# A change to a kernel

A Trainium2 kernel in raw Bass. Each change is traced through the code before it is run; then its result is given, and at the end why.

## The inputs

From the reference program:

~~~python
D_MODEL = 1024
BATCH = 1
SEQ = 128
DEPTH = 2
DEC_BATCH = 1
DEC_SEQ = 512
PAST_LEN = 128
GRID_W = 64
HEAD_DIM = 64
FNET_GROUPS = 8
FNET_GROUP_DIM = 64
FNET_WIDTH = FNET_GROUPS * FNET_GROUP_DIM
CONV_WIDTH = 512
CONV_K = 31
ATTN_HEADS = 8
ATTN_KV_HEADS = 2
ATTN_GROUP = ATTN_HEADS // ATTN_KV_HEADS
ATTN_Q = ATTN_HEADS * HEAD_DIM
ATTN_KV = ATTN_KV_HEADS * HEAD_DIM
WIN_HEADS = 8
WIN_KV_HEADS = 2
WIN_GROUP = WIN_HEADS // WIN_KV_HEADS
WIN_Q = WIN_HEADS * HEAD_DIM
WIN_KV = WIN_KV_HEADS * HEAD_DIM
WINDOW = 128
Q_BLOCK = 128
ROPE_THETA = 10000.0
N_BRANCH = 4
IN_SIZES = (FNET_WIDTH, 2 * CONV_WIDTH, ATTN_Q, ATTN_KV, ATTN_KV, WIN_Q, WIN_KV, WIN_KV, N_BRANCH * D_MODEL)
IN_COLS = sum(IN_SIZES)
N_KEYS = 128
N_EXPERTS = N_KEYS * N_KEYS
PEER_HEADS = 8
PEER_QDIM = 256
PEER_HALF = PEER_QDIM // 2
PEER_TOPK = 16
PEER_CHUNK = 128
EPS = 1e-6
NEG_INF = -1e30
kernel_name = "hybrid_diffusion_prefix_peer_step"
~~~

The reference program's inputs, by name, type and shape:

~~~text
x_prompt: float32 [1, 128, 1024]
x_sample: float32 [1, 512, 1024]
cache_attn_k: float32 [1, 2, 128, 2, 64]
cache_attn_v: float32 [1, 2, 128, 2, 64]
cache_win_k: float32 [1, 2, 128, 2, 64]
cache_win_v: float32 [1, 2, 128, 2, 64]
c: float32 [1, 1024]
c_ctx: float32 [1024]
norm1_g: float32 [2, 1024]
norm2_g: float32 [2, 1024]
w_ada: float32 [2, 1024, 6144]
b_ada: float32 [2, 6144]
w_in: float32 [2, 1024, 7168]
b_gate: float32 [2, 4, 1024]
w_fourier_out: float32 [2, 512, 1024]
conv_dw: float32 [2, 31, 512]
conv_b: float32 [2, 512]
conv_ln_g: float32 [2, 512]
conv_ln_b: float32 [2, 512]
w_conv_out: float32 [2, 512, 1024]
q_norm_g: float32 [2, 64]
k_norm_g: float32 [2, 64]
w_attn_out: float32 [2, 512, 1024]
win_sink: float32 [2, 8]
w_win_out: float32 [2, 512, 1024]
w_out: float32 [2, 1024, 1024]
w_peer_q: float32 [2, 1024, 2048]
peer_subkeys: float32 [2, 2, 128, 128]
peer_u: float32 [2, 16384, 1024]
peer_v: float32 [2, 16384, 1024]
final_norm_g: float32 [1024]
~~~

## The kernel

This version passes the check below. Parts that the changes do not touch are left out, as marked.

~~~python
from contextlib import ExitStack
import numpy as np
import concourse.bass as bass
from concourse import mybir
F32 = mybir.dt.float32
I32 = mybir.dt.int32
U32 = mybir.dt.uint32
ALU = mybir.AluOpType
ACT = mybir.ActivationFunctionType
AX = mybir.AxisListType
P = 128
D = 1024
DEPTH = 2
KD = D // P
TILES = 5
TOK = TILES * P
LAT = TOK - P
HALF = TOK // 2
HEADS, KVH, HD = 8, 2, 64
GROUP = HEADS // KVH
UNITS = 2 * HEADS
TAPS = 31
PAD = TAPS // 2
CONV = 512
CJ = CONV // P
SPAN = P + 2 * PAD + LAT
CPAD = SPAN + 2 * PAD
EXPERTS = 16384
PH = 8
TOPK = 16
SLOTS = PH * TOPK
EPS = 1e-6
SCALE = HD ** -0.5
NEG = -1e30 / SCALE
N_MOD, N_CP, N_QP, N_MG, N_OP, N_PQ = 24, 4, 8, 32, 4, 8
AT_CP = N_MOD
AT_QP = AT_CP + N_CP
AT_MG = AT_QP + N_QP
AT_OP = AT_MG + N_MG
AT_PQ = AT_OP + N_OP
LOADS = AT_PQ + N_PQ
WS = 4
SLOT_W = 2048
RING = 16
GROUPS = SLOTS // RING
V_DVE = [b for b in range(RING) if b % 3 == 0]
V_PE = [b for b in range(RING) if b % 3]
DVE_U = SLOTS
DVE_TILE = SLOTS + GROUPS * len(V_DVE)
PE_TILE = GROUPS * len(V_PE)
PP = {}
# ... lines 52 to 55 left out
PPW = _o
class Sig:
    def __init__(self, sem, per, first):
        self.sem, self.per, self.first = sem, per, first
    def at(self, layer, n):
        return layer * self.per + (n + self.first)
# ... lines 62 to 75 left out
SMALL = 1264
def program(nc, ws, cst, tabs, masks, ppd, cvec, rowd, fing, skd, kcd, vcd, tables_u, tables_v, xin,
            y_out, nk_out):
    with ExitStack() as ctx:
        def sb(name, shape, dt=F32):
            return ctx.enter_context(nc.sbuf_tensor(name, shape, dt))
        def sig(name, per=1, first=0):
            return Sig(ctx.enter_context(nc.semaphore(name)), per, first)
        x = sb("x", [P, TILES, D])
        hT = sb("hT", [P, KD, TOK])
        A = sb("A", [P, 2560 + 1792 + 6400])
        Fin = A[:, 0:2560].rearrange("p (t n) -> p t n", t=TILES)
        V = A[:, 2560:4352].rearrange("p (b n) -> p b n", b=7)
        TM = A[:, 4352:10752].rearrange("p (t n) -> p t n", t=TILES)
        SC = A[:, 0:10240].rearrange("p (t h k) -> p t h k", t=TILES, h=UNITS)
        M = sb("M", [P, TILES * D])
        convh = M[:, 0:CJ * CPAD].rearrange("p (j n) -> p j n", j=CJ)
        SQ = M[:, 0:CJ * SPAN].rearrange("p (j n) -> p j n", j=CJ)
        G = M[:, 2880:4160].rearrange("p (c n) -> p c n", c=2)
        RSTD = M[:, 4192:4192 + SPAN]
        Pb = [M[:, i * 640:(i + 1) * 640] for i in range(2)]
        PT = [M[:, 1280 + i * 640:1280 + (i + 1) * 640] for i in range(2)]
        MK = M[:, 2560:3584]
        QO = M[:, 3584:4608]
        mT = M[:, :].rearrange("p (k n) -> p k n", k=KD)
        h2 = M[:, :].rearrange("p (t n) -> p t n", t=TILES)
        B = sb("B", [P, 10240 + WS * SLOT_W])
        BR = B[:, 0:10240].rearrange("p (b j n) -> p b j n", b=4, j=CJ)
        YC = B[:, 5120:5120 + CJ * SPAN].rearrange("p (j n) -> p j n", j=CJ)
        Wt = [B[:, 10240 + s * SLOT_W:10240 + (s + 1) * SLOT_W] for s in range(WS)]
        XS = [B[:, 0:1024], B[:, 1024:2048]]
        JX = B[:, 3584:4608]
        AR = B[:, 0:6 * 256]
        QS = [B[:, 2048 + i * 640:2048 + (i + 1) * 640] for i in range(2)]
        ring = [B[:, i * 1024:(i + 1) * 1024] for i in range(RING)]
        junk = [B[:, (RING + i) * 1024:(RING + i + 1) * 1024] for i in range(2)]
        R = sb("R", [P, 5376])
        CS = R[:, 0:4096].rearrange("p (c t n) -> p c t n", c=2, t=4)
        C1, S1 = R[:, 4096:4224], R[:, 4224:4352]
        qT = R[0:64, 0:2048].rearrange("p (u n) -> p u n", u=UNITS)
        kTa = R[0:64, 2048:3584].rearrange("p (v n) -> p v n", v=KVH)
        kTw = R[0:64, 3584:5376].rearrange("p (v n) -> p v n", v=KVH)
        grow = R[:, 0:4096].rearrange("p (v s n) -> p v s n", v=2, s=2)
        EI = R[:, 4096:4096 + TILES * SLOTS].bitcast(I32)
        GT = R[:, 4736:4736 + TILES * SLOTS]
        T = sb("T", [P, 640])
        SG = [TM[:, 0, 0:640], TM[:, 0, 640:1280]]
        PR = TM[:, 1, 0:640]
        hf = hT[:, :, :].rearrange("p k n -> p (k n)")
        acc = [hf[:, 0:1024], hf[:, 1024:2048]]
        early, steady = Small(B[:, 8192:8192 + SMALL]), Small(hf[:, 2048:2048 + SMALL])
        diag = [hf[:, 3840 + i * P:3840 + (i + 1) * P] for i in range(len(V_PE))]
        ew = T[:, 0:SLOTS]
        dots = T[:, SLOTS:2 * SLOTS]
        st_idx = [sb(f"st_idx{i}", [P, RING], I32) for i in range(2)]
        cs = sb("cs", [P, 4, P])
        ident, onesD, BC, BSn = [cs[:, i, :] for i in range(4)]
        rope = sb("rope", [P, 2, 4, HD])
        io = sb("io", [P, 2 * TOPK + DEPTH])
        pp = sb("pp", [P, DEPTH, PPW])
        cT = sb("cT", [P, KD, 32])
        row = sb("row", [P, DEPTH, 2 * HD + HEADS])
        nsink = sb("nsink", [P, HEADS])
        skT = sb("skT", [P, 2, P])
        wgt = skT[:, 0, :]
        adaT = sb("adaT", [P, 48, 2])
        aff = sb("aff", [P, 2, 4, KD])
        s1 = sb("s1", [P, 4 * TILES])
        sm = sb("sm", [P, 8, 2])
        nrm = sb("nrm", [P, 3, 10])
        ps = ctx.enter_context(nc.psum_tensor("ps", [P, 8, 512], F32))
        cst_in = sig("cst_in")
        layer_done = sig("layer_done", 1, 1)
        w_in = [sig(f"w_in{s}", 16 * LOADS // WS) for s in range(WS)]
        w_used = sig("w_used", LOADS, WS)
        c_pad = sig("c_pad")
        silu_c = sig("silu_c")
        mod_ev = sig("mod_ev")
        mod_t = sig("mod_t")
# ... lines 155 to 163 left out
        qp_ps = sig("qp_ps", N_QP * (TILES - 1))
        qp_ev = sig("qp_ev", N_QP * TILES, 4)
        tab_in = sig("tab_in", 16)
        fo_ps = sig("fo_ps", CJ)
# ... lines 168 to 170 left out
        cv_y = sig("cv_y", 1)
        ln_mp = sig("ln_mp", 1)
        ln_d = sig("ln_d", 1)
        ln_sq = sig("ln_sq", 1)
        ln_vp = sig("ln_vp", 1)
        ln_v = sig("ln_v", 1)
        ln_sr = sig("ln_sr", 1)
        ln_n = sig("ln_n", 1)
        ln_o = sig("ln_o", 1)
        kq_s = sig("kq_s", TILES)
        kq_r = sig("kq_r", TILES)
        kq_ok = sig("kq_ok", 1)
        kt_ps = sig("kt_ps", 1)
        kt_ev = sig("kt_ev", 1)
        kv_in = sig("kv_in", 16 * 4)
        qs_ok = sig("qs_ok", TILES)
        qt_ps = sig("qt_ps", TILES)
        qt_a = sig("qt_a", TILES)
        qt_d = sig("qt_d", TILES)
        a_s = sig("a_s", UNITS * TILES)
# ... lines 191 to 237 left out
        def _(sp):
            for dst, src in ((x[:, :, :], xin.rearrange("(t p) n -> p t n", p=P)),
# ... lines 240 to 244 left out
                             (row[:, :, :], rowd.partition_broadcast(P))):
                sp.dma_start(dst, src).then_inc(cst_in.sem, 16)
            with sp.Fori(0, DEPTH) as l:
                sp.wait_ge(layer_done.sem, layer_done.at(l, 0))
# ... lines 249 to 251 left out
                def load(n, s, width):
                    sp.wait_ge(w_used.sem, w_used.at(l, n + 1 - WS))
                    sp.dma_start(Wt[s][:, 0:width], ws[bass.ds((l * LOADS + n) * P, P), 0:width])\
                        .then_inc(w_in[s].sem, 16)
# ... lines 256 to 259 left out
                sp.wait_ge(ln_o.sem, ln_o.at(l, 1))
                sp.dma_start(MK, masks[:, :]).then_inc(kv_in.sem, 16)
                sp.dma_start(kTa[:, :, 4 * P:5 * P], kcd[bass.ds(l * 2 * HD, HD), :]
                             .rearrange("p (v n) -> p v n", v=KVH)).then_inc(kv_in.sem, 16)
                sp.dma_start(kTw[:, :, 6 * P:7 * P], kcd[bass.ds(l * 2 * HD + HD, HD), :]
                             .rearrange("p (v n) -> p v n", v=KVH)).then_inc(kv_in.sem, 16)
                sp.dma_start(V[:, 6, :], vcd[bass.ds(l * P, P), :]).then_inc(kv_in.sem, 16)
                sp.wait_ge(kq_ok.sem, kq_ok.at(l, 1))
                for i, src in enumerate((TM[:, 0, 512:640], V[:, 0, 0:128], TM[:, 0, 1152:1280], V[:, 0, 128:256])):
                    sp.dma_start(nk_out[bass.ds((l + i * DEPTH) * P, P), :], src).then_inc(nk_done.sem, 16)
                with sp.Fori(AT_MG // WS, AT_OP // WS) as q:
                    for s in range(WS):
# ... lines 272 to 293 left out
                def before_used(t, uv, g, b):
                    if uv == 0 and isinstance(g, int) and g == 0:
                        t, uv, g = t - 1, 1, GROUPS
                    if uv == 0 or isinstance(g, int) and g == 0:
                        pool.wait_ge(dve_used.sem, dve_used.at(l, t * DVE_TILE + (g + uv * GROUPS) * RING + b + 1 - RING))
                    elif b in V_DVE:
                        pool.wait_ge(dve_used.sem, dve_used.at(l, t * DVE_TILE + g * len(V_DVE)
                                                               + (DVE_U - len(V_DVE) + V_DVE.index(b) + 1)))
                    else:
                        pool.wait_ge(pe_used.sem, pe_used.at(l, t * PE_TILE + g * len(V_PE)
                                                             + (V_PE.index(b) + 1 - len(V_PE))))
                    pool.sem_inc(pool_go.sem, 1)
# ... lines 306 to 328 left out
        def _(pe):
            def arrived(l, n, s):
                pe.wait_ge(w_in[s].sem, w_in[s].at(l, (n + 1) * 16))
            def norm_transposes(l, first):
                for t in range(TILES):
                    bk = 4 + (t % 2) * 2
                    pe.wait_ge(n_xs.sem, n_xs.at(l, first + t + 1))
                    if t >= 2:
                        pe.wait_ge(n_ht.sem, n_ht.at(l, first + t - 1))
                    for k in range(KD):
                        last = pe.transpose(ps[:, bk + k // 4, (k % 4) * P:(k % 4 + 1) * P], XS[t % 2][:, k * P:(k + 1) * P], ident)
                    last.then_inc(n_tp.sem, 1)
# ... lines 341 to 344 left out
            with pe.Fori(0, DEPTH) as l:
# ... lines 346 to 377 left out
                with pe.Fori(0, N_QP // WS) as q:
                    for s in range(WS):
                        arrived(l, q + AT_QP // WS, s)
                        for t in range(TILES):
                            g = s * TILES + t
                            pe.wait_ge(qp_ev.sem, qp_ev.at(l, q * WS * TILES + g + 1 - 4))
                            for k in range(KD):
                                last = pe.matmul(ps[:, g % 4, 0:256], hT[:, k, t * P:(t + 1) * P],
                                                 Wt[s][:, k * 256:(k + 1) * 256], start=(k == 0), stop=(k == KD - 1))
                            last.then_inc(qp_ps.sem if t < TILES - 1 else w_used.sem, 1)
                pe.wait_ge(qp_ev.sem, qp_ev.at(l, N_QP * TILES))
                pe.wait_ge(tab_in.sem, tab_in.at(l, 16))
                h = SPAN // 2
                def channel_means(src, bank0):
                    for bank in range(2):
                        for j in range(CJ):
                            last = pe.matmul(ps[:, bank0 + bank, 0:h], onesD, src[:, j, bank * h:(bank + 1) * h],
                                             start=(j == 0), stop=(j == CJ - 1))
                    return last
                pe.wait_ge(cv_y.sem, cv_y.at(l, 1))
                channel_means(YC, 2).then_inc(ln_mp.sem, 1)
                for j in range(CJ):
                    if j == 1:
                        pe.wait_ge(ln_sq.sem, ln_sq.at(l, 1))
                        channel_means(SQ, 2).then_inc(ln_vp.sem, 1)
                    pe.wait_ge(fo_g.sem, fo_g.at(l, j))
                    cols = slice(j * P, (j + 1) * P)
                    for c, tab in enumerate((C1, S1)):
                        for t in range(4):
                            pe.matmul(ps[:, 4 + 2 * c, :], Fin[:, t + 1, cols], CS[:, c, t, :], start=(t == 0), stop=(t == 3))
                        last = pe.matmul(ps[:, 5 + 2 * c, 0:P], Fin[:, 0, cols], tab, start=True, stop=True)
                    last.then_inc(fo_ps.sem, 1)
                    pe.wait_ge(fo_g.sem, fo_g.at(l, j + 1))
                    pe.wait_ge(fo_o.sem, fo_o.at(l, j))
                    for bank, lo, hi in ((0, P, TOK), (1, 0, P)):
                        pe.matmul(ps[:, bank, 0:hi - lo], BC, G[:, 0, lo:hi], start=True, stop=False)
                        last = pe.matmul(ps[:, bank, 0:hi - lo], BSn, G[:, 1, lo:hi], start=False, stop=True)
                    last.then_inc(fo_ops.sem, 1)
                pe.wait_ge(fo_o.sem, fo_o.at(l, CJ))
                pe.wait_ge(kq_ok.sem, kq_ok.at(l, 1))
                pe.sem_inc(pe_go.sem, 1)
                for t in range(TILES):
                    for i, c in enumerate((512, 576, 1152, 1216)):
                        last = pe.transpose(ps[0:HD, t, i * P:(i + 1) * P], TM[:, t, c:c + HD], ident)
                last.then_inc(kt_ps.sem, 1)
                pe.wait_ge(kt_ev.sem, kt_ev.at(l, 1))
                pe.wait_ge(kv_in.sem, kv_in.at(l, 64))
                pe.wait_ge(pads.sem, pads.at(l, 2))
                def attention(n, t):
# ... lines 427 to 430 left out
                    for u in range(UNITS):
                        last = pe.transpose(ps[0:HD, u // 4, (u % 4) * P:(u % 4 + 1) * P], QO[:, u * HD:(u + 1) * HD], ident)
                    last.then_inc(qt_ps.sem, 1)
                    pe.wait_ge(qt_a.sem, qt_a.at(l, n + 1))
                    pe.wait_ge(qt_d.sem, qt_d.at(l, n + 1))
                    def scores(u):
                        pe.wait_ge(a_exp.sem, a_exp.at(l, u0 + u - 1))
                        pe.sem_inc(pe_go.sem, 1)
                        q, bk, kv = qT[:, u, :], (u % 2) * 2, (u % HEADS) // GROUP
                        if t is None:
                            keys = kTa[:, kv, 5 * P:6 * P] if u < HEADS else kTw[:, kv, 0:P]
                            last = pe.matmul(ps[:, bk, 0:P], q, keys, start=True, stop=True)
                        elif u < HEADS:
                            for i in range(2):
                                last = pe.matmul(ps[:, bk + i, 0:HALF], q, kTa[:, kv, i * HALF:(i + 1) * HALF],
                                                 start=True, stop=True)
                        else:
                            pe.matmul(ps[:, bk, 0:3 * P], q, kTw[:, kv, bass.ds(t * P, 3 * P)], start=True, stop=False)
                            pe.matmul(ps[:, bk, 0:P], ident, MK[:, bass.ds(t * 2 * P, P)], start=False, stop=False)
                            pe.matmul(ps[:, bk, 2 * P:3 * P], ident, MK[:, bass.ds(t * 2 * P + P, P)], start=False, stop=True)
                            last = pe.matmul(ps[:, bk, 3 * P:4 * P], q, kTw[:, kv, 6 * P:7 * P], start=True, stop=True)
                        last.then_inc(a_s.sem, 1)
                    def transposes(u):
                        pe.wait_ge(a_exp.sem, a_exp.at(l, u0 + u + 1))
                        pe.wait_ge(a_pa.sem, a_pa.at(l, u0 + u))
                        pe.wait_ge(a_pd.sem, a_pd.at(l, u0 + u))
                        if u < 2:
                            pe.wait_ge(ot_ev.sem, ot_ev.at(l, n))
                        split = dve_blocks(t, u)
                        for i in range(blocks(t, u)):
                            bank, o = (4, i) if i < split else (5, i - split)
                            last = pe.transpose(ps[:, bank, o * P:(o + 1) * P], Pb[u % 2][:, i * P:(i + 1) * P], ident)
                        last.then_inc(a_t.sem, 1)
                    def values(u):
# ... lines 465 to 494 left out
                for i in range(8):
                    pe.wait_ge(rw_dg.sem, rw_dg.at(l, i + 1))
                    pe.wait_ge(rw_ev.sem, rw_ev.at(l, i - 1))
                    pe.matmul(ps[:, i % 2, :], onesD, T[:, 0:512], start=True, stop=True).then_inc(rw_ps.sem, 1)
                pe.wait_ge(rw_ev.sem, rw_ev.at(l, 8))
                pe.wait_ge(ot_ev.sem, ot_ev.at(l, TILES))
# ... lines 501 to 545 left out
                    def key_scores(i):
                        hp = q * 8 + i
                        pe.wait_ge(pq_q.sem, pq_q.at(l, hp + 1))
                        pe.wait_ge(pq_s.sem, pq_s.at(l, hp - 1))
                        for t in range(TILES):
                            last = pe.matmul(ps[:, (i % 2) * 2 + t // 4, (t % 4) * P:(t % 4 + 1) * P],
                                             QS[i % 2][:, t * P:(t + 1) * P], skT[:, i % 2, :], start=True, stop=True)
                        last.then_inc(pq_sp.sem, 1)
# ... lines 554 to 566 left out
                def group_sums(t, g, first, last):
                    for i, b in enumerate(V_PE):
                        pe.wait_ge(diag_ok.sem, diag_ok.at(l, t * PE_TILE + g * len(V_PE) + i + 1))
                        pe.wait_ge(got[b].sem, got[b].at(l, (t * 2 * GROUPS + GROUPS + g + 1) * 16))
                        for c in range(2):
                            mm = pe.matmul(ps[:, 6 + c, :], diag[i], ring[b][:, c * 512:(c + 1) * 512],
                                           start=(first and i == 0), stop=(last and i == len(V_PE) - 1))
                        mm.then_inc(pe_used.sem, 1)
# ... lines 575 to 580 left out
        def _(act):
            def norm(l, first, kind):
                n = first // TILES + 1
                act.wait_ge(n_ssq.sem, n_ssq.at(l, n))
                act.activation(s1[:, TILES:2 * TILES], s1[:, 0:TILES], ACT.Sqrt).then_inc(n_sq.sem, 1)
                for t in range(TILES):
                    bk = 4 + (t % 2) * 2
                    act.wait_ge(n_tp.sem, n_tp.at(l, first + t + 1))
                    for k in range(KD):
                        last = act.activation(hT[:, k, t * P:(t + 1) * P], ps[:, bk + k // 4, (k % 4) * P:(k % 4 + 1) * P],
                                              ACT.Identity, bias=aff[:, min(t, 1), 2 * kind + 1, k:k + 1],
                                              scale=aff[:, min(t, 1), 2 * kind, k:k + 1])
                    last.then_inc(n_ht.sem, 1)
# ... lines 594 to 602 left out
            with act.Fori(0, DEPTH) as l:
                ppl = pp[:, :, :].rearrange("p l n -> p (l n)")
                def par(name, i):
                    return ppl[:, bass.ds(l * PPW + (PP[name][0] + i), 1)]
# ... lines 607 to 614 left out
                act.wait_ge(pads.sem, pads.at(l, 1))
                for c in range(N_QP):
                    for t in range(TILES):
                        g = c * TILES + t
                        if t < TILES - 1:
                            act.wait_ge(qp_ps.sem, qp_ps.at(l, c * (TILES - 1) + t + 1))
                        else:
                            act.wait_ge(w_used.sem, w_used.at(l, AT_QP + c + 1))
                        src = ps[:, g % 4, 0:256]
                        if c < 2:
                            last = act.copy(Fin[:, t, c * 256:(c + 1) * 256], src)
                        elif c < 6:
                            o = (0, 256, 640, 896)[c - 2]
                            last = act.copy(TM[:, t, o:o + 256], src)
                        elif c == 6:
                            act.copy(TM[:, t, 512:640], src[:, 0:P])
                            last = act.copy(TM[:, t, 1152:1280], src[:, P:2 * P])
                        else:
                            last = act.copy(V[:, t, :], src)
                        last.then_inc(qp_ev.sem, 1)
                act.wait_ge(cp_ev.sem, cp_ev.at(l, CJ))
                act.wait_ge(ln_d.sem, ln_d.at(l, 1))
                act.activation(SQ, YC, ACT.Square).then_inc(ln_sq.sem, 1)
                for j in range(CJ):
                    act.wait_ge(fo_ps.sem, fo_ps.at(l, j + 1))
                    if j:
                        act.wait_ge(fo_ops.sem, fo_ops.at(l, j))
                    for c in range(2):
                        act.copy(G[:, c, P:TOK], ps[:, 4 + 2 * c, :])
                        last = act.copy(G[:, c, 0:P], ps[:, 5 + 2 * c, 0:P])
                    last.then_inc(fo_g.sem, 1)
                    act.wait_ge(fo_ops.sem, fo_ops.at(l, j + 1))
                    act.copy(BR[:, 0, j, P:TOK], ps[:, 0, :])
                    act.copy(BR[:, 0, j, 0:P], ps[:, 1, 0:P]).then_inc(fo_o.sem, 1)
                act.wait_ge(ln_v.sem, ln_v.at(l, 1))
                act.activation(RSTD, RSTD, ACT.Sqrt).then_inc(ln_sr.sem, 1)
                act.wait_ge(ln_n.sem, ln_n.at(l, 1))
                for j in range(CJ):
                    act.activation(BR[:, 1, j, 0:P], YC[:, j, 0:P], ACT.Silu, bias=par("lb", j), scale=par("lg", j))
                    last = act.activation(BR[:, 1, j, P:TOK], YC[:, j, P + 2 * PAD:SPAN], ACT.Silu,
                                          bias=par("lb", j), scale=par("lg", j))
                last.then_inc(ln_o.sem, 1)
                with act.Fori(0, TILES) as t:
                    act.wait_ge(kq_s.sem, kq_s.at(l, t + 1))
                    act.activation(nrm[:, 1, :], nrm[:, 0, :], ACT.Sqrt).then_inc(kq_r.sem, 1)
                act.wait_ge(kt_ps.sem, kt_ps.at(l, 1))
                for t in range(TILES):
                    blk = 5 if t == 0 else t - 1
                    act.copy(kTa[:, :, blk * P:(blk + 1) * P], ps[0:HD, t, 0:256].rearrange("p (v n) -> p v n", v=2))
                    last = act.copy(kTw[:, :, t * P:(t + 1) * P], ps[0:HD, t, 256:512].rearrange("p (v n) -> p v n", v=2))
                last.then_inc(kt_ev.sem, 1)
                def attention(n, t):
                    u0 = n * UNITS
                    if t is not None:
                        act.wait_ge(ot_ps.sem, ot_ps.at(l, n))
                    flat = A[:, 4352:10752]
                    base = n * 1280
                    act.copy(QO[:, 0:512], flat[:, bass.ds(base, 512)])
                    act.copy(QO[:, 512:1024], flat[:, bass.ds(base + 640, 512)]).then_inc(qs_ok.sem, 1)
                    act.wait_ge(qt_ps.sem, qt_ps.at(l, n + 1))
                    act.copy(qT[:, 0:8, :], ps[0:HD, 0:2, :].rearrange("p b (u n) -> p (b u) n", n=P)).then_inc(qt_a.sem, 1)
                    def exps(u):
                        act.wait_ge(a_m.sem, a_m.at(l, u0 + u + 1))
                        if u >= 2:
                            act.wait_ge(a_t.sem, a_t.at(l, u0 + u - 1))
                        bk, e = (u % 2) * 2, u % 2
                        nb = blocks(t, u)
                        if nb == 5:
                            src = ps[:, bk:bk + 2, 0:HALF]
                            dst = Pb[e].rearrange("p (i n) -> p i n", i=2)
                        else:
                            src, dst = ps[:, bk, 0:nb * P], Pb[e][:, 0:nb * P]
                        if u >= HEADS:
                            h = u - HEADS
                            act.activation(sm[:, 3, e:e + 1], nsink[:, h:h + 1], ACT.Exp, bias=sm[:, 1, e:e + 1], scale=-1.0)
                        act.activation(dst, src, ACT.Exp, bias=sm[:, 1, e:e + 1], scale=SCALE,
                                       accum_out=sm[:, 2, e:e + 1]).then_inc(a_exp.sem, 1)
                    def pt_copy(u):
                        nb, split = blocks(t, u), dve_blocks(t, u)
                        if nb == split:
                            act.sem_inc(a_pa.sem, 1)
                            return
                        act.wait_ge(a_t.sem, a_t.at(l, u0 + u + 1))
                        if u >= 2:
                            act.wait_ge(a_o.sem, a_o.at(l, u0 + u - 1))
                        act.copy(PT[u % 2][:, split * P:nb * P], ps[:, 5, 0:(nb - split) * P]).then_inc(a_pa.sem, 1)
                    for u in range(UNITS + 1):
                        if u < UNITS:
                            exps(u)
                        if u:
                            pt_copy(u - 1)
                    act.wait_ge(ot_ps.sem, ot_ps.at(l, n + 1))
                    brf = B[:, 5120:10240].rearrange("p (b n) -> p b n", b=8)
                    act.copy(brf[:, :, bass.ds(n * P, P)],
                             ps[:, 4:6, :].rearrange("p b (j n) -> p (b j) n", n=P)).then_inc(ot_ev.sem, 1)
# ... lines 710 to 748 left out
            act.wait_ge(f_ss.sem, 1)
            act.activation(s1[:, TILES:2 * TILES], s1[:, 0:TILES], ACT.Sqrt).then_inc(f_sq.sem, 1)
        @block.vector
        def _(v):
            def square_sum(t):
                return v.scalar_tensor_tensor(out=JX, in0=x[:, t, :], scalar=1.0, in1=x[:, t, :], op0=ALU.mult, op1=ALU.mult,
                                              accum_out=s1[:, 2 * TILES + t:2 * TILES + t + 1])
            def inverse_roots(ssq, sq, at_sq):
                v.drain()
                v.tensor_scalar(out=s1[:, 0:TILES], in0=s1[:, 2 * TILES:3 * TILES], scalar1=1.0 / D, scalar2=EPS,
                                op0=ALU.mult, op1=ALU.add).then_inc(ssq.sem, 1)
                v.wait_ge(sq.sem, at_sq)
                v.reciprocal(s1[:, 3 * TILES:4 * TILES], s1[:, TILES:2 * TILES])
                v.drain()
            def norm(l, first):
                inverse_roots(n_ssq, n_sq, n_sq.at(l, first // TILES + 1))
                for t in range(TILES):
                    if t >= 2:
                        v.wait_ge(n_tp.sem, n_tp.at(l, first + t - 1))
                    v.tensor_scalar(out=XS[t % 2], in0=x[:, t, :], scalar1=s1[:, 3 * TILES + t:3 * TILES + t + 1], scalar2=None,
                                    op0=ALU.mult).then_inc(n_xs.sem, 1)
            xf = x[:, :, :].rearrange("p t n -> p (t n)")
            v.memset(cT[:, :, 2:32], 0.0).then_inc(c_pad.sem, 1)
# ... lines 772 to 780 left out
            with v.Fori(0, DEPTH) as l:
                ppl = pp[:, :, :].rearrange("p l n -> p (l n)")
                rowl = row[:, :, :].rearrange("p l n -> p (l n)")
                def par(name, i=0, n=1):
                    return ppl[:, bass.ds(l * PPW + (PP[name][0] + i), n)]
                def rowp(o, n):
                    return rowl[:, bass.ds(l * (2 * HD + HEADS) + o, n)]
                v.wait_ge(w_used.sem, w_used.at(l, N_MOD))
# ... lines 789 to 810 left out
                for j in range(CJ):
# ... lines 812 to 814 left out
                    v.tensor_tensor(out=convh[:, j, 3 * PAD + P:3 * PAD + TOK], in0=ps[:, bk, :], in1=G[:, j % 2, P:TOK],
                                    op=ALU.mult).then_inc(cp_ev.sem, 1)
                v.drain()
                for j in range(CJ):
                    v.tensor_scalar(out=YC[:, j, :], in0=convh[:, j, 0:SPAN], scalar1=par("cw", j * TAPS),
                                    scalar2=par("cb", j), op0=ALU.mult, op1=ALU.add)
                chf = M[:, 0:CJ * CPAD]
                with v.Fori(1, TAPS) as k:
                    v.drain()
                    for j in range(CJ):
                        v.scalar_tensor_tensor(out=YC[:, j, :], in0=chf[:, bass.ds(k + j * CPAD, SPAN)],
                                               scalar=ppl[:, bass.ds(l * PPW + k + (PP["cw"][0] + j * TAPS), 1)],
                                               in1=YC[:, j, :], op0=ALU.mult, op1=ALU.add)
                v.drain().then_inc(cv_y.sem, 1)
                h = SPAN // 2
                v.wait_ge(ln_mp.sem, ln_mp.at(l, 1))
                for j in range(CJ):
                    y2 = YC[:, j, :].rearrange("p (b n) -> p b n", b=2)
                    last = v.tensor_tensor(out=y2, in0=y2, in1=ps[:, 2:4, 0:h], op=ALU.subtract)
                last.then_inc(ln_d.sem, 1)
                v.wait_ge(ln_vp.sem, ln_vp.at(l, 1))
                v.tensor_scalar(out=RSTD.rearrange("p (b n) -> p b n", b=2), in0=ps[:, 2:4, 0:h], scalar1=EPS, scalar2=None,
                                op0=ALU.add).then_inc(ln_v.sem, 1)
                v.wait_ge(ln_sr.sem, ln_sr.at(l, 1))
                v.reciprocal(RSTD, RSTD)
                v.drain()
                for j in range(CJ):
                    last = v.tensor_tensor(out=YC[:, j, :], in0=YC[:, j, :], in1=RSTD, op=ALU.mult)
                last.then_inc(ln_n.sem, 1)
                v.wait_ge(qp_ev.sem, qp_ev.at(l, N_QP * TILES))
                v.sem_inc(dve_go.sem, 1)
                tmf = A[:, 4352:10752]
                with v.Fori(0, TILES) as t:
                    heads = tmf[:, bass.ds(t * 1280, 640)].rearrange("p (h d) -> p h d", d=HD)
                    sq = T[:, :].rearrange("p (h d) -> p h d", d=HD)
                    v.drain()
                    v.tensor_tensor(out=sq, in0=heads, in1=heads, op=ALU.mult)
                    v.drain()
                    v.tensor_reduce(out=nrm[:, 2, :], in_=sq, axis=AX.X, op=ALU.add)
                    v.drain()
                    v.tensor_scalar(out=nrm[:, 0, :], in0=nrm[:, 2, :], scalar1=1.0 / HD, scalar2=EPS, op0=ALU.mult,
                                    op1=ALU.add).then_inc(kq_s.sem, 1)
                    v.wait_ge(kq_r.sem, kq_r.at(l, t + 1))
                    v.reciprocal(nrm[:, 2, :], nrm[:, 1, :])
                    v.drain()
                    v.tensor_tensor(out=heads, in0=heads, in1=nrm[:, 2, :].unsqueeze(2).broadcast_to([P, 10, HD]), op=ALU.mult)
                    v.drain()
                    for o, lo, hi in ((0, 0, HEADS), (HD, HEADS, HEADS + KVH)):
                        hh = tmf[:, bass.ds(t * 1280 + lo * HD, (hi - lo) * HD)].rearrange("p (h d) -> p h d", d=HD)
                        v.tensor_tensor(out=hh, in0=hh, in1=rowp(o, HD).unsqueeze(1).broadcast_to([P, hi - lo, HD]), op=ALU.mult)
                rpf = rope[:, :, :, :].rearrange("p c t d -> p (c t d)")
                with v.Fori(0, TILES - 1) as t:
                    for part in range(2):
                        heads = tmf[:, bass.ds(t * 1280 + (1280 + part * 640), 640)].rearrange("p (h d) -> p h d", d=HD)
                        sw = T[:, :].rearrange("p (h d) -> p h d", d=HD)
                        hd = HD // 2
                        v.drain()
                        for a, b in ((0, hd), (hd, 0)):
                            v.tensor_tensor(out=sw[:, :, a:a + hd], in0=heads[:, :, b:b + hd],
                                            in1=rpf[:, bass.ds(t * HD + (4 * HD + a), hd)].unsqueeze(1).broadcast_to([P, 10, hd]),
                                            op=ALU.mult)
                        v.drain()
                        v.tensor_tensor(out=heads, in0=heads,
                                        in1=rpf[:, bass.ds(t * HD, HD)].unsqueeze(1).broadcast_to([P, 10, HD]), op=ALU.mult)
                        v.drain()
                        v.tensor_tensor(out=heads, in0=heads, in1=sw, op=ALU.add)
                v.drain().then_inc(kq_ok.sem, 1)
                def attention(n, t):
                    u0 = n * UNITS
                    v.wait_ge(qt_ps.sem, qt_ps.at(l, n + 1))
                    v.tensor_copy(qT[:, 8:16, :], ps[0:HD, 2:4, :].rearrange("p b (u n) -> p (b u) n", n=P)).then_inc(qt_d.sem, 1)
                    def maxima(u):
                        bk, e = (u % 2) * 2, u % 2
                        nb = blocks(t, u)
                        v.wait_ge(a_s.sem, a_s.at(l, u0 + u + 1))
                        if nb == 5:
                            v.tensor_reduce(out=sm[:, 0, e:e + 1], in_=ps[:, bk:bk + 2, 0:HALF], axis=AX.XY, op=ALU.max)
                        else:
                            v.tensor_reduce(out=sm[:, 0, e:e + 1], in_=ps[:, bk, 0:nb * P], axis=AX.X, op=ALU.max)
                        v.drain()
                        if u < HEADS:
                            last = v.tensor_scalar(out=sm[:, 1, e:e + 1], in0=sm[:, 0, e:e + 1], scalar1=-SCALE, scalar2=None,
                                                   op0=ALU.mult)
                        else:
                            last = v.tensor_scalar(out=sm[:, 1, e:e + 1], in0=sm[:, 0, e:e + 1], scalar1=-SCALE,
                                                   scalar2=nsink[:, u - HEADS:u - HEADS + 1], op0=ALU.mult, op1=ALU.min)
                        last.then_inc(a_m.sem, 1)
                    def pt_copy(u):
                        w = dve_blocks(t, u) * P
                        e = u % 2
                        v.wait_ge(a_t.sem, a_t.at(l, u0 + u + 1))
                        if u >= 2:
                            v.wait_ge(a_o.sem, a_o.at(l, u0 + u - 1))
                        v.tensor_copy(PT[e][:, 0:w], ps[:, 4, 0:w]).then_inc(a_pd.sem, 1)
                        if u >= HEADS:
                            v.tensor_tensor(out=sm[:, 5, e:e + 1], in0=sm[:, 2, e:e + 1], in1=sm[:, 3, e:e + 1], op=ALU.add)
                            v.drain()
                            v.reciprocal(sm[:, 4, e:e + 1], sm[:, 5, e:e + 1])
                        else:
                            v.reciprocal(sm[:, 4, e:e + 1], sm[:, 2, e:e + 1])
                        v.drain()
                    def out(u):
                        v.wait_ge(a_o.sem, a_o.at(l, u0 + u + 1))
                        v.tensor_scalar(out=QO[:, u * HD:(u + 1) * HD], in0=ps[:, 6 + u % 2, 0:HD],
                                        scalar1=sm[:, 4, u % 2:u % 2 + 1], scalar2=None, op0=ALU.mult).then_inc(a_on.sem, 1)
                    for u in range(UNITS + 2):
                        if u < UNITS:
                            maxima(u)
                        if 1 <= u <= UNITS:
                            pt_copy(u - 1)
                        if u >= 2:
                            out(u - 2)
# ... lines 927 to 929 left out
                for i in range(8):
# ... lines 931 to 933 left out
                    v.tensor_tensor(out=T[:, 0:512].rearrange("p (j n) -> p j n", j=4),
                                    in0=ident.unsqueeze(1).broadcast_to([P, 4, P]),
                                    in1=adaT[:, j0:j0 + 4, (i // 2) % 2].unsqueeze(2).broadcast_to([P, 4, P]),
                                    op=ALU.mult).then_inc(rw_dg.sem, 1)
                mf = M[:, :]
                with v.Fori(0, KD) as j:
                    for b in range(4):
# ... lines 941 to 945 left out
                        v.tensor_tensor(out=to.rearrange("p (b n) -> p b n", b=2), in0=ps[:, bk:bk + 2, 0:HALF],
                                        in1=SG[b % 2].rearrange("p (b n) -> p b n", b=2), op=ALU.mult).then_inc(mg_ev.sem, 1)
                        v.drain()
                        if b:
# ... lines 950 to 952 left out
                for t in range(TILES):
# ... lines 954 to 958 left out
                    v.tensor_tensor(out=JX.rearrange("p (b n) -> p b n", b=2), in0=ps[:, bk:bk + 2, :],
                                    in1=grow[:, 0, min(t, 1), :].rearrange("p (b n) -> p b n", b=2), op=ALU.mult).then_inc(op_x.sem, 1)
                    v.drain()
                    v.tensor_tensor(out=x[:, t, :], in0=x[:, t, :], in1=JX, op=ALU.add)
# ... lines 963 to 1026 left out
                def group_products(t, g):
                    for b in range(RING):
                        v.wait_ge(got[b].sem, got[b].at(l, (t * 2 * GROUPS + g + 1) * 16))
                        v.wait_ge(dve_used.sem, dve_used.at(l, t * DVE_TILE + g * RING + (b - 1)))
                        v.scalar_tensor_tensor(out=junk[b % 2], in0=ring[b], scalar=1.0, in1=M[:, bass.ds(t * D, D)],
                                               op0=ALU.mult, op1=ALU.mult, accum_out=dots[:, bass.ds(g * RING + b, 1)])\
                            .then_inc(dve_used.sem, 1)
# ... lines 1034 to 1047 left out
                def group_sums(t, g):
                    for i, b in enumerate(V_DVE):
                        v.wait_ge(got[b].sem, got[b].at(l, (t * 2 * GROUPS + GROUPS + g + 1) * 16))
                        v.wait_ge(dve_used.sem, dve_used.at(l, t * DVE_TILE + g * len(V_DVE) + (DVE_U + i - 1)))
                        v.scalar_tensor_tensor(out=acc[i % 2], in0=ring[b], scalar=wgt[:, bass.ds(g * RING + b, 1)],
                                               in1=acc[i % 2], op0=ALU.mult, op1=ALU.add).then_inc(dve_used.sem, 1)
                def residual(t, s):
                    v.drain()
# ... lines 1056 to 1066 left out
                def tile(t, s, more):
                    with v.Fori(0, GROUPS) as g:
                        group_products(t, g)
                    weights(t)
                    with v.Fori(0, GROUPS) as g:
                        group_sums(t, g)
                        if more:
                            best_experts(steady, t + 1, g)
                    residual(t, s)
# ... lines 1076 to 1085 left out
            for t in range(TILES):
                v.scalar_tensor_tensor(out=h2[:, t, :], in0=x[:, t, :], scalar=s1[:, 3 * TILES + t:3 * TILES + t + 1],
                                       in1=R[:, 0:D], op0=ALU.mult, op1=ALU.mult).then_inc(f_y.sem, 1)
def blocks(t, u):
    return 1 if t is None else 5 if u < HEADS else 4
def dve_blocks(t, u):
    return (blocks(t, u) + 1) // 2
# ... lines 1093 to 1096 left out
    def dft(n):
        a = 2 * np.pi * ((np.arange(n)[:, None] * np.arange(n)[None, :]) % n).astype(f8) / n
        return np.cos(a) / np.sqrt(n), np.sin(a) / np.sqrt(n)
# ... lines 1100 to 1116 left out
    lo, up, no = np.where(k >= q, 0, NEG), np.where(k <= q, 0, NEG), np.full((P, P), NEG)
    mask = np.concatenate([m for t in range(4) for m in (no if t == 0 else lo, no if t == 3 else up)], 1).astype(np.float32)
    return cst, tab, mask
def kernel(**inp):
    import concourse.bacc as bacc
    from concourse.bass_utils import run_bass_kernel_spmd as run
    g = {k: np.asarray(v) for k, v in inp.items()}
    def cols(w, width=256):
        d, k, n = w.shape
        return w.reshape(d, k // P, P, n // width, width).transpose(0, 3, 2, 1, 4).reshape(d, n // width, P, -1)
    w_in = g["w_in"]
    f, c_a, c_g, aq, ak, av, wq, wk, wv, gl = np.split(
        w_in, np.cumsum([512, 512, 512, 512, 128, 128, 512, 128, 128]), axis=2)
    conv = np.stack([c_a.reshape(DEPTH, D, CJ, P), c_g.reshape(DEPTH, D, CJ, P)], 3).reshape(DEPTH, D, 1024)
    branch = [g["w_fourier_out"], g["w_conv_out"], g["w_attn_out"], g["w_win_out"]]
    merge = []
    for b in range(4):
        gates = cols(gl[:, :, b * D:(b + 1) * D], P)
        merge.append(np.concatenate([gates, cols(branch[b], P), np.zeros((DEPTH, KD, P, 512), np.float32)], 3))
    merge = np.stack(merge, 2).reshape(DEPTH, N_MG, P, SLOT_W)
    ws = np.concatenate([cols(g["w_ada"]), cols(conv), cols(f), cols(aq), cols(wq), cols(np.concatenate([ak, wk, av, wv], 2)),
                         merge, cols(g["w_out"]), cols(g["w_peer_q"])], 1).reshape(DEPTH * LOADS * P, SLOT_W)
    def pt(a):
        return a.reshape(DEPTH, -1, P).transpose(2, 0, 1)
    cw = g["conv_dw"].reshape(DEPTH, TAPS, CJ, P).transpose(3, 0, 2, 1).reshape(P, DEPTH, -1)
    ppd = np.concatenate([pt(g["norm1_g"]), pt(g["norm2_g"]), pt(g["b_ada"]), pt(g["b_gate"].reshape(DEPTH, -1)), cw,
                          pt(g["conv_b"]), pt(g["conv_ln_g"]), pt(g["conv_ln_b"])], 2).reshape(P, -1)
    cvec = np.stack([g["c_ctx"], g["c"][0]], 1).reshape(KD, P, 2).transpose(1, 0, 2).reshape(P, -1)
    rowd = np.concatenate([g["q_norm_g"], g["k_norm_g"], g["win_sink"]], 1)
    skd = g["peer_subkeys"].transpose(0, 3, 1, 2).reshape(DEPTH * P, 2 * P)
    kcd = np.stack([g["cache_attn_k"][0], g["cache_win_k"][0]], 1).transpose(0, 1, 4, 3, 2).reshape(DEPTH * 2 * HD, KVH * P)
    vcd = np.concatenate([g["cache_attn_v"][0].reshape(DEPTH * P, P), g["cache_win_v"][0].reshape(DEPTH * P, P)], 1)
    xin = np.concatenate([g["x_prompt"][0], g["x_sample"][0]], 0)
    cst, tab, mask = shape_constants()
    arrays = dict(ws=ws, cst=cst, tabs=tab, masks=mask, ppd=ppd, cvec=cvec, rowd=rowd, fing=g["final_norm_g"], skd=skd,
                  kcd=kcd, vcd=vcd, tables_u=g["peer_u"].reshape(-1, D), tables_v=g["peer_v"].reshape(-1, D), xin=xin)
    arrays = {k: np.ascontiguousarray(a) for k, a in arrays.items()}
    nc = bacc.Bacc("TRN2", target_bir_lowering=False, num_devices=1)
    args = [nc.dram_tensor(k, a.shape, F32, kind="ExternalInput").ap() for k, a in arrays.items()]
    y = nc.dram_tensor("y", (TOK, D), F32, kind="ExternalOutput").ap()
    nk = nc.dram_tensor("nk", (4 * DEPTH * P, P), F32, kind="ExternalOutput").ap()
# ... lines 1158 to 1162 left out
~~~

## The check

Each version is built for the chip and then run in the instruction-level simulator with its race detector on. The run must end, and the outputs must be finite and agree with the reference within bounds. A version can fail by a data race, a semaphore race, a deadlock, NaN or inf, wrong values, a read of memory that it has not written, or a refusal by the build. The simulator fills memory that was never written with NaN and refuses most reads of bytes that still belong to an earlier tile.

## Change 1, to the kernel above

~~~diff
--- before.py
+++ after.py
@@ -115,6 +115,7 @@
         qT = R[0:64, 0:2048].rearrange("p (u n) -> p u n", u=UNITS)
         kTa = R[0:64, 2048:3584].rearrange("p (v n) -> p v n", v=KVH)
         kTw = R[0:64, 3584:5376].rearrange("p (v n) -> p v n", v=KVH)
+        nrm = [R[:, 4400 + i * 50:4450 + i * 50] for i in range(3)]
         grow = R[:, 0:4096].rearrange("p (v s n) -> p v s n", v=2, s=2)
         EI = R[:, 4096:4096 + TILES * SLOTS].bitcast(I32)
         GT = R[:, 4736:4736 + TILES * SLOTS]
@@ -142,7 +143,6 @@
         aff = sb("aff", [P, 2, 4, KD])
         s1 = sb("s1", [P, 4 * TILES])
         sm = sb("sm", [P, 8, 2])
-        nrm = sb("nrm", [P, 3, 10])
         ps = ctx.enter_context(nc.psum_tensor("ps", [P, 8, 512], F32))
         cst_in = sig("cst_in")
         layer_done = sig("layer_done", 1, 1)
@@ -177,8 +177,8 @@
         ln_sr = sig("ln_sr", 1)
         ln_n = sig("ln_n", 1)
         ln_o = sig("ln_o", 1)
-        kq_s = sig("kq_s", TILES)
-        kq_r = sig("kq_r", TILES)
+        kq_s = sig("kq_s", 1)
+        kq_r = sig("kq_r", 1)
         kq_ok = sig("kq_ok", 1)
         kt_ps = sig("kt_ps", 1)
         kt_ev = sig("kt_ev", 1)
@@ -397,7 +397,7 @@
                 pe.wait_ge(cv_y.sem, cv_y.at(l, 1))
                 channel_means(YC, 2).then_inc(ln_mp.sem, 1)
                 for j in range(CJ):
-                    if j == 1:
+                    if j == 2:
                         pe.wait_ge(ln_sq.sem, ln_sq.at(l, 1))
                         channel_means(SQ, 2).then_inc(ln_vp.sem, 1)
                     pe.wait_ge(fo_g.sem, fo_g.at(l, j))
@@ -446,8 +446,8 @@
                                                  start=True, stop=True)
                         else:
                             pe.matmul(ps[:, bk, 0:3 * P], q, kTw[:, kv, bass.ds(t * P, 3 * P)], start=True, stop=False)
-                            pe.matmul(ps[:, bk, 0:P], ident, MK[:, bass.ds(t * 2 * P, P)], start=False, stop=False)
-                            pe.matmul(ps[:, bk, 2 * P:3 * P], ident, MK[:, bass.ds(t * 2 * P + P, P)], start=False, stop=True)
+                            pe.matmul(ps[:, bk, :].rearrange("p (a c n) -> p a c n", a=2, c=2)[:, :, 0, :], ident,
+                                      MK[:, bass.ds(t * 2 * P, 2 * P)].rearrange("p (a n) -> p a n", a=2), start=False, stop=True)
                             last = pe.matmul(ps[:, bk, 3 * P:4 * P], q, kTw[:, kv, 6 * P:7 * P], start=True, stop=True)
                         last.then_inc(a_s.sem, 1)
                     def transposes(u):
@@ -621,17 +621,20 @@
                         else:
                             act.wait_ge(w_used.sem, w_used.at(l, AT_QP + c + 1))
                         src = ps[:, g % 4, 0:256]
-                        if c < 2:
-                            last = act.copy(Fin[:, t, c * 256:(c + 1) * 256], src)
-                        elif c < 6:
-                            o = (0, 256, 640, 896)[c - 2]
+                        if c < 4:
+                            o = (0, 256, 640, 896)[c]
                             last = act.copy(TM[:, t, o:o + 256], src)
-                        elif c == 6:
+                        elif c == 4:
                             act.copy(TM[:, t, 512:640], src[:, 0:P])
                             last = act.copy(TM[:, t, 1152:1280], src[:, P:2 * P])
+                        elif c == 5:
+                            last = act.copy(V[:, t, :], src)
                         else:
-                            last = act.copy(V[:, t, :], src)
+                            last = act.copy(Fin[:, t, (c - 6) * 256:(c - 5) * 256], src)
                         last.then_inc(qp_ev.sem, 1)
+                    if c == 6:
+                        act.wait_ge(kq_s.sem, kq_s.at(l, 1))
+                        act.activation(nrm[1], nrm[0], ACT.Sqrt).then_inc(kq_r.sem, 1)
                 act.wait_ge(cp_ev.sem, cp_ev.at(l, CJ))
                 act.wait_ge(ln_d.sem, ln_d.at(l, 1))
                 act.activation(SQ, YC, ACT.Square).then_inc(ln_sq.sem, 1)
@@ -654,9 +657,6 @@
                     last = act.activation(BR[:, 1, j, P:TOK], YC[:, j, P + 2 * PAD:SPAN], ACT.Silu,
                                           bias=par("lb", j), scale=par("lg", j))
                 last.then_inc(ln_o.sem, 1)
-                with act.Fori(0, TILES) as t:
-                    act.wait_ge(kq_s.sem, kq_s.at(l, t + 1))
-                    act.activation(nrm[:, 1, :], nrm[:, 0, :], ACT.Sqrt).then_inc(kq_r.sem, 1)
                 act.wait_ge(kt_ps.sem, kt_ps.at(l, 1))
                 for t in range(TILES):
                     blk = 5 if t == 0 else t - 1
@@ -826,42 +826,31 @@
                                                scalar=ppl[:, bass.ds(l * PPW + k + (PP["cw"][0] + j * TAPS), 1)],
                                                in1=YC[:, j, :], op0=ALU.mult, op1=ALU.add)
                 v.drain().then_inc(cv_y.sem, 1)
-                h = SPAN // 2
-                v.wait_ge(ln_mp.sem, ln_mp.at(l, 1))
-                for j in range(CJ):
-                    y2 = YC[:, j, :].rearrange("p (b n) -> p b n", b=2)
-                    last = v.tensor_tensor(out=y2, in0=y2, in1=ps[:, 2:4, 0:h], op=ALU.subtract)
-                last.then_inc(ln_d.sem, 1)
-                v.wait_ge(ln_vp.sem, ln_vp.at(l, 1))
-                v.tensor_scalar(out=RSTD.rearrange("p (b n) -> p b n", b=2), in0=ps[:, 2:4, 0:h], scalar1=EPS, scalar2=None,
-                                op0=ALU.add).then_inc(ln_v.sem, 1)
-                v.wait_ge(ln_sr.sem, ln_sr.at(l, 1))
-                v.reciprocal(RSTD, RSTD)
-                v.drain()
-                for j in range(CJ):
-                    last = v.tensor_tensor(out=YC[:, j, :], in0=YC[:, j, :], in1=RSTD, op=ALU.mult)
-                last.then_inc(ln_n.sem, 1)
-                v.wait_ge(qp_ev.sem, qp_ev.at(l, N_QP * TILES))
+                v.wait_ge(qp_ev.sem, qp_ev.at(l, 5 * TILES))
                 v.sem_inc(dve_go.sem, 1)
                 tmf = A[:, 4352:10752]
-                with v.Fori(0, TILES) as t:
-                    heads = tmf[:, bass.ds(t * 1280, 640)].rearrange("p (h d) -> p h d", d=HD)
+                NH = HEADS + KVH
+                def heads_of(t, lo=0, hi=NH):
+                    return tmf[:, bass.ds(t * 1280 + lo * HD, (hi - lo) * HD)].rearrange("p (h d) -> p h d", d=HD)
+                for t in range(TILES):
                     sq = T[:, :].rearrange("p (h d) -> p h d", d=HD)
-                    v.drain()
-                    v.tensor_tensor(out=sq, in0=heads, in1=heads, op=ALU.mult)
-                    v.drain()
-                    v.tensor_reduce(out=nrm[:, 2, :], in_=sq, axis=AX.X, op=ALU.add)
-                    v.drain()
-                    v.tensor_scalar(out=nrm[:, 0, :], in0=nrm[:, 2, :], scalar1=1.0 / HD, scalar2=EPS, op0=ALU.mult,
-                                    op1=ALU.add).then_inc(kq_s.sem, 1)
-                    v.wait_ge(kq_r.sem, kq_r.at(l, t + 1))
-                    v.reciprocal(nrm[:, 2, :], nrm[:, 1, :])
-                    v.drain()
-                    v.tensor_tensor(out=heads, in0=heads, in1=nrm[:, 2, :].unsqueeze(2).broadcast_to([P, 10, HD]), op=ALU.mult)
-                    v.drain()
-                    for o, lo, hi in ((0, 0, HEADS), (HD, HEADS, HEADS + KVH)):
-                        hh = tmf[:, bass.ds(t * 1280 + lo * HD, (hi - lo) * HD)].rearrange("p (h d) -> p h d", d=HD)
-                        v.tensor_tensor(out=hh, in0=hh, in1=rowp(o, HD).unsqueeze(1).broadcast_to([P, hi - lo, HD]), op=ALU.mult)
+                    v.tensor_tensor(out=sq, in0=heads_of(t), in1=heads_of(t), op=ALU.mult)
+                    v.drain()
+                    v.tensor_reduce(out=nrm[2][:, t * NH:(t + 1) * NH], in_=sq, axis=AX.X, op=ALU.add)
+                    v.drain()
+                v.tensor_scalar(out=nrm[0], in0=nrm[2], scalar1=1.0 / HD, scalar2=EPS, op0=ALU.mult, op1=ALU.add)\
+                    .then_inc(kq_s.sem, 1)
+                v.wait_ge(kq_r.sem, kq_r.at(l, 1))
+                v.reciprocal(nrm[2], nrm[1])
+                v.drain()
+                for t in range(TILES):
+                    v.tensor_tensor(out=heads_of(t), in0=heads_of(t),
+                                    in1=nrm[2][:, t * NH:(t + 1) * NH].unsqueeze(2).broadcast_to([P, NH, HD]), op=ALU.mult)
+                v.drain()
+                for t in range(TILES):
+                    for o, lo, hi in ((0, 0, HEADS), (HD, HEADS, NH)):
+                        v.tensor_tensor(out=heads_of(t, lo, hi), in0=heads_of(t, lo, hi),
+                                        in1=rowp(o, HD).unsqueeze(1).broadcast_to([P, hi - lo, HD]), op=ALU.mult)
                 rpf = rope[:, :, :, :].rearrange("p c t d -> p (c t d)")
                 with v.Fori(0, TILES - 1) as t:
                     for part in range(2):
@@ -879,6 +868,21 @@
                         v.drain()
                         v.tensor_tensor(out=heads, in0=heads, in1=sw, op=ALU.add)
                 v.drain().then_inc(kq_ok.sem, 1)
+                h = SPAN // 2
+                v.wait_ge(ln_mp.sem, ln_mp.at(l, 1))
+                for j in range(CJ):
+                    y2 = YC[:, j, :].rearrange("p (b n) -> p b n", b=2)
+                    last = v.tensor_tensor(out=y2, in0=y2, in1=ps[:, 2:4, 0:h], op=ALU.subtract)
+                last.then_inc(ln_d.sem, 1)
+                v.wait_ge(ln_vp.sem, ln_vp.at(l, 1))
+                v.tensor_scalar(out=RSTD.rearrange("p (b n) -> p b n", b=2), in0=ps[:, 2:4, 0:h], scalar1=EPS, scalar2=None,
+                                op0=ALU.add).then_inc(ln_v.sem, 1)
+                v.wait_ge(ln_sr.sem, ln_sr.at(l, 1))
+                v.reciprocal(RSTD, RSTD)
+                v.drain()
+                for j in range(CJ):
+                    last = v.tensor_tensor(out=YC[:, j, :], in0=YC[:, j, :], in1=RSTD, op=ALU.mult)
+                last.then_inc(ln_n.sem, 1)
                 def attention(n, t):
                     u0 = n * UNITS
                     v.wait_ge(qt_ps.sem, qt_ps.at(l, n + 1))
@@ -1134,7 +1138,7 @@
         gates = cols(gl[:, :, b * D:(b + 1) * D], P)
         merge.append(np.concatenate([gates, cols(branch[b], P), np.zeros((DEPTH, KD, P, 512), np.float32)], 3))
     merge = np.stack(merge, 2).reshape(DEPTH, N_MG, P, SLOT_W)
-    ws = np.concatenate([cols(g["w_ada"]), cols(conv), cols(f), cols(aq), cols(wq), cols(np.concatenate([ak, wk, av, wv], 2)),
+    ws = np.concatenate([cols(g["w_ada"]), cols(conv), cols(aq), cols(wq), cols(np.concatenate([ak, wk, av, wv], 2)), cols(f),
                          merge, cols(g["w_out"]), cols(g["w_peer_q"])], 1).reshape(DEPTH * LOADS * P, SLOT_W)
     def pt(a):
         return a.reshape(DEPTH, -1, P).transpose(2, 0, 1)
~~~

### Trace

1. The diff, in order.
 - `nrm` leaves its own tensor for three 50-column views of `R`, columns 4400 to 4550.
 - `kq_s` and `kq_r` go from 5 increments a layer to 1.
 - PE runs the variance means (`SQ`, banks 2 and 3) at `j == 2` instead of `j == 1`.
 - Two mask matmuls become one with a stepped output in bank `bk`.
 - ACT's evacuation is reordered: chunks 0 to 3 to `TM`, 4 to `TM`, 5 to `V`, 6 and 7 to `Fin`, with one Sqrt after chunk 6.
 - ACT's Sqrt loop after `ln_o` goes.
 - On the vector engine the LayerNorm block moves behind the head norms and RoPE; the wait becomes `5 * TILES`; the head norm is batched.
 - The host moves `cols(f)` behind the k/v columns.

2. Do the weight chunks match the new destinations? `N_QP` is 8. aq gives chunks 0 and 1, wq 2 and 3, ak/wk 4, av/wv 5, f 6 and 7. The offsets `(0, 256, 640, 896)[c]` are the old ones with c shifted by 2, and `(c - 6) * 256` gives 0 and 256 in `Fin`. Every `TM` column from 0 to 1280 is written by chunks 0 to 4. Matches.

3. Does the vector engine see complete `TM`? `qp_ev` has per = 40 and first = 4, so `at(0, 25)` is 29 and `at(1, 25)` is 69. The 25th evacuation of a layer is c = 4, t = 4. ACT is a strict FIFO in the Trainium skill's page on PSUM, and the increment sits on the second copy of each c = 4 pair, as before. The `TM` data are in place.

4. Who owns `R[:, 4400:4550]`? The DFT views `CS`, `C1` and `S1` end at 4352. `kTw` on partitions 0 to 63 covers 3584 to 5376: v = 0 is 3584 to 4480, v = 1 is 4480 to 5376. So `nrm` meets block 6 of v = 0 (4352 to 4480) and block 0 of v = 1 (4480 to 4608). Block 6 is written by the SP DMA after `ln_o`. `ln_o` follows `ln_n`, which the vector engine now gives after `v.drain().then_inc(kq_ok.sem, 1)`, thus after its last read of `nrm[2]`. Block 0 is written by ACT after `kt_ps`, which PE gives after `kq_ok`. Both are ordered. `EI` of the previous layer spans 4096 to 4736; its pool use is left out and nothing printed contradicts the order.

5. Is `nrm` written before it is read? Five `tensor_reduce` trips fill `nrm[2]` columns 0 to 10, through 40 to 50, with a drain after each. `tensor_scalar` writes all 50 of `nrm[0]`, ACT writes `nrm[1]` after `kq_s`, and `reciprocal` follows `kq_r`. `at(l, 1)` is l + 1, one increment per layer on each semaphore. T is re-written by trip t + 1 only after the drain behind the reduce of trip t. Head multiplications and the gain multiplications are separated by a drain, and the RoPE loop opens with one. Closed.

6. Can the new waits lock? ACT stops after chunk 6 for `kq_s`. The vector engine needs the conv taps, then 25 evacuations, both earlier. PE's chunk 7 stalls at most until ACT resumes. After `kq_r`, ACT evacuates chunk 7; PE passes `qp_ev` 40, gives `ln_mp`; the vector engine, past `kq_ok`, subtracts and gives `ln_d`; ACT squares, gives `ln_sq`, then serves the Fourier loop. PE at j = 0 and 1 needs only `fo_g` and `fo_o`, both after `ln_sq` on ACT. At j = 2 `ln_sq` is 1 already. No cycle.

7. The mask matmul: `ps[:, bk, :]` viewed as (2, 2, 128) with c = 0 gives columns 0 to 128 and 256 to 384, the two old targets. The moving operand is `MK` from t * 256 for 256 columns, lo then up. Width 256 fits a bank, dim 0 is partitions, and it accumulates on the columns the first matmul wrote. Values are the same.

8. What did `kq_ok` stand for? Before the change, the LayerNorm block ran ahead of `kq_ok` on the vector engine, so `kq_ok` followed the read of the variance. Now it precedes that block. Users of `kq_ok`: SP, which has already waited on `ln_o`; and PE, after its Fourier loop:
`pe.wait_ge(fo_o.sem, fo_o.at(l, CJ))`, `pe.wait_ge(kq_ok.sem, kq_ok.at(l, 1))`, then `pe.transpose(ps[0:HD, t, i * P:(i + 1) * P], ...)` for t = 0 to 4. These write banks 0 to 4, columns 0 to 512, partitions 0 to 63.

9. Who else is in banks 2 and 3 then? The vector engine: `v.wait_ge(ln_vp.sem, ...)`, then `v.tensor_scalar(out=RSTD..., in0=ps[:, 2:4, 0:h], ...)` with h = 335, giving `ln_v`. Its bytes overlap the transposes for t = 2 and t = 3 (columns 0 to 335, partitions 0 to 63). Is there a path from this read to the PE transposes?
 - `ln_v` is waited on only by ACT, at `act.wait_ge(ln_v.sem, ln_v.at(l, 1))`, after its whole Fourier loop.
 - The fourth `fo_o` comes from inside that loop, so it is earlier on ACT than the wait on `ln_v`. ACT's loop waits only on `fo_ps` and `fo_ops`, both from PE.
 - `kq_ok` is earlier on the vector engine than the read.
 - `ln_sq`, waited on by PE at j = 2, follows `ln_d`, the mean subtraction, also earlier than the read.
No path exists.

10. Is time alone a shelter? PE gives `ln_vp` at j = 2, then runs two more Fourier rounds with ACT before the transposes, so the read probably finishes first in the clock. It is still not ordered: a late vector engine would take transposed keys as variances. The Trainium skill's page on PSUM asks for a semaphore guard by bank and quadrant, and says that a TensorE write against a VectorE read of one bank × quadrant collides. Partitions 0 to 63 are shared quadrants.

11. Remaining places. The mean read `ps[:, 2:4, 0:h]` before `ln_d` is ordered ahead of the second `channel_means` by `ln_d`, `ln_sq`. Banks 0, 1 and 4 for the transposes: banks 0 and 1 are freed by `fo_o`, bank 4 by `fo_g`. ACT's kt copies follow `ln_o`. `V` out to DRAM follows `ln_o`. The pool lines behind `pads` are left out and not judged.

12. Weighing: values, memory and progress all close. The one fault is the moved `kq_ok`, which drops the order between the vector engine's variance read in banks 2 and 3 and PE's key transposes there. It holds in both layers and on every schedule as a missing order. The forecast is that the race detector reports a data race on PSUM.

Verdict before the run: it fails with a data race (chance of passing: 6 in 100).

### Result

The version failed with a data race.

~~~text
PsumBankConflict: PSUM bank conflict (core 0): PE WRITE(ps) and the earlier DVE READ(ps) both use PSUM bank 2, partitions 0-31, and nothing orders them: the earlier instruction is DVE instruction #231 and engine PE is only synchronized with DVE instructions through #230.
Prior Instruction I-5900 : DVE TensorScalarPtr wait:S[ln_vp]>=R[DVE_tmp_5483] out=[dt.float32@M_set+4192:[[5120, 128], [1, 670]]] in=[dt.float32@ps_set+1024:[[4096, 128], [512, 2], [1, 335]], 0.000001] op0=AluOpType.add reverse0=False op1=AluOpType.bypass reverse1=False apply_transpose=False is_tensor_scalar_addr=False is_scalar_tensor_tensor=False is_tensor_tensor_scan=False negate_second_output=False  update:S[ln_v]++1
Current Instruction I-2603 :  PE Matmult out=[dt.float32@ps_set+1024:[[4096, 64], [1, 128]]] in=[dt.float32@cs_set:[[512, 128], [1, 128]], dt.float32@A_set+7424:[[10752, 128], [1, 64]]] start_tensor_calc=True stop_tensor_calc=True is_transpose=True tile_size=(128, 64) tile_position=(0, 0) 
~~~

## Trying a fix

Steps 8 and 9 found it: DVE #231 is the `RSTD` read of `ps[:, 2:4, 0:h]`, raising `ln_v`. PE's synchronization through #230 stops just before it, and the transpose writes bank 2. A PE wait on `ln_v` supplies the edge and covers bank 3.

~~~diff
--- before.py
+++ after.py
@@ -416,4 +416,5 @@
                 pe.wait_ge(fo_o.sem, fo_o.at(l, CJ))
                 pe.wait_ge(kq_ok.sem, kq_ok.at(l, 1))
+                pe.wait_ge(ln_v.sem, ln_v.at(l, 1))
                 pe.sem_inc(pe_go.sem, 1)
                 for t in range(TILES):
~~~

`ln_v.at(l, 1)` is l + 1, matching one increment per layer. PE gives `ln_vp` at `j == 2`, before the new wait, and the vector engine needs nothing later from PE, so no cycle forms. The next layer's increment needs the next `ln_vp` and is ordered after this wait. A second fault may still hide in `nrm` sharing `R` with `EI`, or in left-out pool lines; nothing printed shows one, so passing is likely. Chance of passing: 87 in 100.

The patched version passed the check.

The run confirms that a PE wait on `ln_v` closes the reported conflict, and no second fault showed in the simulator; the patched version was not run on a chip. The patch cures the fault and keeps all of the change. It gives up a possible overlap: `pe_go` and the transposes for t = 0 and 1 also wait for the read. By the printed lines the wait could stand just before t = 2; that placement was not run. The forecast's remark on pool lines rested on left-out code.

## Why change 1 failed

In the passing kernel the variance read stood before `kq_ok` on the vector engine, so PE's wait on `kq_ok` covered it too. Nothing else did: `ln_v` went to ACT only.

The deciding rule is in the Trainium skill's page on PSUM: guard by bank and quadrant. That page says such a collision raises an error and spoils the read, so on a chip the run could end with that error and wrong variances if the two overlap. Not run.

The trace in hindsight. Steps 8 and 9 decided it, and they hold. Step 4, on the previous layer's pool use of `EI`, rested on left-out lines, and step 11 left the lines behind `pads` unjudged. The patched version keeps the new `nrm` views, the reordered chunks and the merged mask matmul, so its run settles those for the simulator only.

To carry over. When a block moves past a semaphore increment on its engine, list every wait on that semaphore and check whether a waiter relied on it for any read or write in the block, in PSUM or in SBUF. Here the transposes reuse banks 2 and 3, so PE needs an event from the read itself or from after it.
